# Inverse square roots of the ten norms moved from GpSimd `pow` to a ScalarE Sqrt followed by a VectorE reciprocal

A Trainium2 kernel in raw Bass, reviewed for correctness before it was run.

## The reference

~~~python
import math
import jax, jax.numpy as jnp
from jax import lax
import numpy as np
D_MODEL = 1024
BATCH = 1
SEQ = 256
DEPTH = 2
DEC_BATCH = 8
DEC_SEQ = 1
PAST_LEN = 1024
PAGE_SIZE = 128
N_MIXERS = 2
N_CONV_LAYERS = (DEPTH + 1) // 2
N_ATTN_LAYERS = DEPTH // 2
PLE_DIM = 256
EPS = 1e-6
D_CONV = D_MODEL
CONV_WIDTH = 31
N_HEADS = 16
QK_NOPE_DIM = 64
QK_ROPE_DIM = 32
V_HEAD_DIM = 64
Q_LORA = 384
KV_LORA = 256
ROPE_THETA = 10000.0
ATTN_SCALE = 1.0 / math.sqrt(QK_NOPE_DIM + QK_ROPE_DIM)
Q_BLOCK = 128
N_GROUPS = 4
EXPERTS_PER_GROUP = 8
N_EXPERTS = N_GROUPS * EXPERTS_PER_GROUP
TOP_K = 2
D_EXPERT = 256
kernel_name = "hybrid_conv_mla_hmoe_decode_step"
def rmsnorm(x, g):
    xf = x.astype(jnp.float32)
    y = xf * lax.rsqrt(jnp.mean(xf * xf, axis=-1, keepdims=True) + EPS)
    return (y * g.astype(jnp.float32)).astype(x.dtype)
def layernorm(x, g, b):
    xf = x.astype(jnp.float32)
    mu = jnp.mean(xf, axis=-1, keepdims=True)
    var = jnp.mean(jnp.square(xf - mu), axis=-1, keepdims=True)
    y = (xf - mu) * lax.rsqrt(var + EPS) * g.astype(jnp.float32) + b.astype(jnp.float32)
    return y.astype(x.dtype)
def rope(x, pos):
    half = QK_ROPE_DIM // 2
    inv_freq = jnp.power(jnp.float32(ROPE_THETA), -jnp.arange(half, dtype=jnp.float32) / half)
    ang = pos.astype(jnp.float32)[:, None] * inv_freq[None, :]
    ang = ang.reshape(ang.shape[:1] + (1,) * (x.ndim - 3) + (half,))
    cos, sin = jnp.cos(ang), jnp.sin(ang)
    xf = x.astype(jnp.float32)
    x1, x2 = xf[..., :half], xf[..., half:]
    return jnp.concatenate([x1 * cos - x2 * sin, x1 * sin + x2 * cos], axis=-1).astype(x.dtype)
def conformer_conv(h, buf, w_pw1, b_pw1, w_dw, b_dw, ln_g, ln_b, w_pw2):
    u = h @ w_pw1 + b_pw1
    u = u[..., :D_CONV] * jax.nn.sigmoid(u[..., D_CONV:])
    full = jnp.concatenate([buf.astype(u.dtype), u], axis=1)
    z = lax.conv_general_dilated(
        full, w_dw[:, None, :].astype(u.dtype), (1,), 'VALID',
        dimension_numbers=('NWC', 'WIO', 'NWC'), feature_group_count=D_CONV) + b_dw
    z = jax.nn.silu(layernorm(z, ln_g, ln_b))
    return z @ w_pw2, full[:, -(CONV_WIDTH - 1):]
def latent_attend(q_lat, q_pe, c_kv, k_pe, mask):
    s = (jnp.einsum('bqhl,bkl->bhqk', q_lat, c_kv)
         + jnp.einsum('bqhr,bkr->bhqk', q_pe, k_pe)).astype(jnp.float32) * ATTN_SCALE
    s = jnp.where(mask[None, None], s, -jnp.inf)
    p = jax.nn.softmax(s, axis=-1).astype(c_kv.dtype)
    return jnp.einsum('bhqk,bkl->bqhl', p, c_kv)
def mla_mixer(h, pos, past_ckv, past_kpe, w_dq, g_q, w_uq, w_dkv, g_kv, w_uk, w_uv, w_o):
    B, T, _ = h.shape
    c_q = rmsnorm(h @ w_dq, g_q)
    q = (c_q @ w_uq).reshape(B, T, N_HEADS, QK_NOPE_DIM + QK_ROPE_DIM)
    q_pe = rope(q[..., QK_NOPE_DIM:], pos)
    q_lat = jnp.einsum('bthn,lhn->bthl', q[..., :QK_NOPE_DIM], w_uk)
    kv = h @ w_dkv
    c_kv = rmsnorm(kv[..., :KV_LORA], g_kv)
    k_pe = rope(kv[..., KV_LORA:], pos)
    if past_ckv is None:
        nb = T // Q_BLOCK
        qb_lat = q_lat.reshape(B, nb, Q_BLOCK, N_HEADS, KV_LORA).swapaxes(0, 1)
        qb_pe = q_pe.reshape(B, nb, Q_BLOCK, N_HEADS, QK_ROPE_DIM).swapaxes(0, 1)
        k_idx = jnp.arange(T)
        def block(args):
            b, ql, qp = args
            q_idx = b * Q_BLOCK + jnp.arange(Q_BLOCK)
            return latent_attend(ql, qp, c_kv, k_pe, k_idx[None, :] <= q_idx[:, None])
        o_lat = lax.map(block, (jnp.arange(nb), qb_lat, qb_pe))
        o_lat = o_lat.swapaxes(0, 1).reshape(B, T, N_HEADS, KV_LORA)
    else:
        P = past_ckv.shape[1]
        keys_ckv = jnp.concatenate([past_ckv.astype(c_kv.dtype), c_kv], axis=1)
        keys_kpe = jnp.concatenate([past_kpe.astype(k_pe.dtype), k_pe], axis=1)
        mask = jnp.arange(P + T)[None, :] <= P + jnp.arange(T)[:, None]
        o_lat = latent_attend(q_lat, q_pe, keys_ckv, keys_kpe, mask)
    o = jnp.einsum('bthl,lhv->bthv', o_lat, w_uv).reshape(B, T, N_HEADS * V_HEAD_DIM)
    return o @ w_o, c_kv, k_pe
def hier_moe(h, w_group, b_group, w_expert, b_expert, w_gate, w_up, w_down):
    B, T, _ = h.shape
    hf = h.astype(jnp.float32)
    g_prob = jax.nn.softmax(hf @ w_group.astype(jnp.float32) + b_group.astype(jnp.float32), axis=-1)
    grp = jnp.argmax(g_prob, axis=-1)
    g_w = jnp.take_along_axis(g_prob, grp[..., None], axis=-1)
    e_logits = (hf @ w_expert.astype(jnp.float32) + b_expert.astype(jnp.float32)).reshape(
        B, T, N_GROUPS, EXPERTS_PER_GROUP)
    e_in = jnp.take_along_axis(e_logits, grp[..., None, None], axis=2)[:, :, 0]
    top_w, top_i = lax.top_k(jax.nn.softmax(e_in, axis=-1), TOP_K)
    top_w = top_w / jnp.sum(top_w, axis=-1, keepdims=True)
    expert_id = grp[..., None] * EXPERTS_PER_GROUP + top_i
    gates = jnp.sum(jax.nn.one_hot(expert_id, N_EXPERTS, dtype=jnp.float32)
                    * (g_w * top_w)[..., None], axis=-2).astype(h.dtype)
    a = jnp.einsum('btd,edf->btef', h, w_gate)
    u = jnp.einsum('btd,edf->btef', h, w_up)
    return jnp.einsum('btef,efd->btd', jax.nn.silu(a) * u * gates[..., None], w_down)
def setup_inputs(seed: int = 0) -> dict:
    key = jax.random.key(seed)
    ks = jax.random.split(key, 36)
    f32 = jnp.float32
    def nrm(k, shape, scale):
        return scale * jax.random.normal(k, shape, f32)
    def gain(k, shape):
        return 1.0 + 0.05 * jax.random.normal(k, shape, f32)
    n_pages = PAST_LEN // PAGE_SIZE
    n_used = DEC_BATCH * n_pages
    n_pool = n_used + n_used // 4
    page_table = jax.random.permutation(ks[7], n_pool)[:n_used].reshape(DEC_BATCH, n_pages).astype(jnp.int32)
    R = QK_ROPE_DIM
    return {
        "x_prompt": nrm(ks[0], (BATCH, SEQ, D_MODEL), 1.0),
        "x_sample": nrm(ks[1], (DEC_BATCH, DEC_SEQ, D_MODEL), 1.0),
        "p_prompt": nrm(ks[2], (DEPTH, BATCH, SEQ, PLE_DIM), 1.0),
        "p_sample": nrm(ks[3], (DEPTH, DEC_BATCH, DEC_SEQ, PLE_DIM), 1.0),
        "state_conv": nrm(ks[4], (N_CONV_LAYERS, DEC_BATCH, CONV_WIDTH - 1, D_CONV), 0.5),
        "cache_ckv": nrm(ks[5], (n_pool, N_ATTN_LAYERS, PAGE_SIZE, KV_LORA), 1.0),
        "cache_kpe": nrm(ks[6], (n_pool, N_ATTN_LAYERS, PAGE_SIZE, R), 1.0),
        "page_table": page_table,
        "norm_mix": gain(ks[8], (DEPTH, D_MODEL)),
        "norm_ffn": gain(ks[9], (DEPTH, D_MODEL)),
        "norm_final": gain(ks[10], (D_MODEL,)),
        "conv_w_pw1": nrm(ks[11], (N_CONV_LAYERS, D_MODEL, 2 * D_CONV), D_MODEL ** -0.5),
        "conv_b_pw1": nrm(ks[12], (N_CONV_LAYERS, 2 * D_CONV), 0.02),
        "conv_w_dw": nrm(ks[13], (N_CONV_LAYERS, CONV_WIDTH, D_CONV), CONV_WIDTH ** -0.5),
        "conv_b_dw": nrm(ks[14], (N_CONV_LAYERS, D_CONV), 0.02),
        "conv_ln_g": gain(ks[15], (N_CONV_LAYERS, D_CONV)),
        "conv_ln_b": nrm(ks[16], (N_CONV_LAYERS, D_CONV), 0.02),
        "conv_w_pw2": nrm(ks[17], (N_CONV_LAYERS, D_CONV, D_MODEL), D_CONV ** -0.5),
        "mla_w_dq": nrm(ks[18], (N_ATTN_LAYERS, D_MODEL, Q_LORA), D_MODEL ** -0.5),
        "mla_g_q": gain(ks[19], (N_ATTN_LAYERS, Q_LORA)),
        "mla_w_uq": nrm(ks[20], (N_ATTN_LAYERS, Q_LORA, N_HEADS * (QK_NOPE_DIM + R)), Q_LORA ** -0.5),
        "mla_w_dkv": nrm(ks[21], (N_ATTN_LAYERS, D_MODEL, KV_LORA + R), D_MODEL ** -0.5),
        "mla_g_kv": gain(ks[22], (N_ATTN_LAYERS, KV_LORA)),
        "mla_w_uk": nrm(ks[23], (N_ATTN_LAYERS, KV_LORA, N_HEADS, QK_NOPE_DIM), KV_LORA ** -0.5),
        "mla_w_uv": nrm(ks[24], (N_ATTN_LAYERS, KV_LORA, N_HEADS, V_HEAD_DIM), KV_LORA ** -0.5),
        "mla_w_o": nrm(ks[25], (N_ATTN_LAYERS, N_HEADS * V_HEAD_DIM, D_MODEL), (N_HEADS * V_HEAD_DIM) ** -0.5),
        "moe_w_group": nrm(ks[26], (DEPTH, D_MODEL, N_GROUPS), D_MODEL ** -0.5),
        "moe_b_group": nrm(ks[27], (DEPTH, N_GROUPS), 0.01),
        "moe_w_expert": nrm(ks[28], (DEPTH, D_MODEL, N_EXPERTS), D_MODEL ** -0.5),
        "moe_b_expert": nrm(ks[29], (DEPTH, N_EXPERTS), 0.01),
        "moe_w_gate": nrm(ks[30], (DEPTH, N_EXPERTS, D_MODEL, D_EXPERT), D_MODEL ** -0.5),
        "moe_w_up": nrm(ks[31], (DEPTH, N_EXPERTS, D_MODEL, D_EXPERT), D_MODEL ** -0.5),
        "moe_w_down": nrm(ks[32], (DEPTH, N_EXPERTS, D_EXPERT, D_MODEL), D_EXPERT ** -0.5),
        "ple_w_in": nrm(ks[33], (DEPTH, PLE_DIM, D_MODEL), PLE_DIM ** -0.5),
        "ple_g": gain(ks[34], (DEPTH, D_MODEL)),
        "ple_w_gate": nrm(ks[35], (DEPTH, D_MODEL, D_MODEL), D_MODEL ** -0.5),
    }
def reference(x_prompt, x_sample, p_prompt, p_sample, state_conv, cache_ckv, cache_kpe, page_table,
              norm_mix, norm_ffn, norm_final,
              conv_w_pw1, conv_b_pw1, conv_w_dw, conv_b_dw, conv_ln_g, conv_ln_b, conv_w_pw2,
              mla_w_dq, mla_g_q, mla_w_uq, mla_w_dkv, mla_g_kv, mla_w_uk, mla_w_uv, mla_w_o,
              moe_w_group, moe_b_group, moe_w_expert, moe_b_expert, moe_w_gate, moe_w_up, moe_w_down,
              ple_w_in, ple_g, ple_w_gate):
    def run(x, p, pos, conv_bufs, past_fn):
        h = x
        new_conv, new_ckv, new_kpe = [], [], []
        for i in range(DEPTH):
            j = i // N_MIXERS
            hn = rmsnorm(h, norm_mix[i])
            if i % N_MIXERS == 0:
                mix, buf = conformer_conv(hn, conv_bufs[j], conv_w_pw1[j], conv_b_pw1[j], conv_w_dw[j],
                                          conv_b_dw[j], conv_ln_g[j], conv_ln_b[j], conv_w_pw2[j])
                new_conv.append(buf)
            else:
                past_ckv, past_kpe = past_fn(j)
                mix, c_kv, k_pe = mla_mixer(hn, pos, past_ckv, past_kpe, mla_w_dq[j], mla_g_q[j], mla_w_uq[j],
                                            mla_w_dkv[j], mla_g_kv[j], mla_w_uk[j], mla_w_uv[j], mla_w_o[j])
                new_ckv.append(c_kv)
                new_kpe.append(k_pe)
            h = h + mix
            h = h + hier_moe(rmsnorm(h, norm_ffn[i]), moe_w_group[i], moe_b_group[i], moe_w_expert[i],
                             moe_b_expert[i], moe_w_gate[i], moe_w_up[i], moe_w_down[i])
            h = h + (p[i] @ ple_w_in[i]) * jax.nn.sigmoid(rmsnorm(h, ple_g[i]) @ ple_w_gate[i])
        return rmsnorm(h, norm_final), jnp.stack(new_conv), jnp.stack(new_ckv), jnp.stack(new_kpe)
    pos_prompt = jnp.arange(x_prompt.shape[1], dtype=jnp.int32)
    zero_bufs = jnp.zeros((N_CONV_LAYERS, x_prompt.shape[0], CONV_WIDTH - 1, D_CONV), x_prompt.dtype)
    y_prompt, conv_state_prompt, ckv_prompt, kpe_prompt = run(
        x_prompt, p_prompt, pos_prompt, zero_bufs, lambda j: (None, None))
    n_seq = page_table.shape[0]
    pos_sample = PAST_LEN + jnp.arange(x_sample.shape[1], dtype=jnp.int32)
    def gather_past(j):
        ckv = cache_ckv[page_table, j].reshape(n_seq, -1, KV_LORA)
        kpe = cache_kpe[page_table, j].reshape(n_seq, -1, QK_ROPE_DIM)
        return ckv, kpe
    y_sample, conv_state_sample, ckv_sample, kpe_sample = run(
        x_sample, p_sample, pos_sample, state_conv, gather_past)
    return (y_prompt, y_sample, conv_state_prompt, conv_state_sample,
            ckv_prompt, kpe_prompt, ckv_sample, kpe_sample)
_drawn_inputs = setup_inputs
def setup_inputs(seed=0):
    import zlib
    import numpy as np
    out = dict(_drawn_inputs(seed))
    spreads = {}
    factors = {}
    for name, (base, spread) in spreads.items():
        noise = np.random.default_rng([zlib.crc32(name.encode()), seed]).standard_normal(out[name].shape)
        drawn = base * np.exp(spread * noise) if base else spread * noise
        out[name] = __import__('jax').numpy.asarray(drawn.astype(out[name].dtype))
    for name, factor in factors.items():
        out[name] = (out[name] * factor).astype(out[name].dtype)
    return out
~~~

## The kernel before

This version passed the check below.

Parts that the change does not touch are left out, as marked.

~~~python
from contextlib import ExitStack
import numpy as np
import concourse.bass as bass
from concourse import mybir
F32 = mybir.dt.float32
I32 = mybir.dt.int32
U32 = mybir.dt.uint32
ALU = mybir.AluOpType
ACT = mybir.ActivationFunctionType
AX = mybir.AxisListType
P = 128
D = 1024
KD = D // P
TP, TS = 256, 8
T = TP + TS
TILES = [(0, 128), (128, 128), (256, TS)]
EPS = 1e-6
CW = 31
E, G, EG = 32, 4, 8
F = 256
FK = F // P
NPAIR = 2 * T
W = 64
XCOLS = NPAIR + W
NXW = (T + W - 1) // W - 1
HALF = NPAIR // 2
NST = (NPAIR + P - 1) // P
PLE = 256
H, DN, DR, DV = 16, 64, 32, 64
QL, KL = 384, 256
KQ, KK = QL // P, KL // P
PAGES, PAGE = 8, 128
PAST = PAGES * PAGE
SCALE = float(1.0 / np.sqrt(DN + DR))
NEG = -1e30
BIG = 3e38
SLOT = 2048
NSLOT = 9
ARENA = 21760
C_ID, C_ONE, C_TRI, C_ROT, C_COS, C_SIN = 0, 128, 256, 384, 512, 512 + T
C_MASK = C_SIN + T
C_IOTA = C_MASK + 384
C_GRP = C_IOTA + NPAIR
C_W64 = C_GRP + E
C_ALL = C_W64 + NXW * E
VEC = [("norm_mix", 2 * KD), ("norm_ffn", 2 * KD), ("ple_g", 2 * KD), ("norm_final", KD), ("conv_ln_g", KD),
       ("conv_ln_b", KD), ("conv_b_dw", KD), ("conv_b_pw1", 2 * KD), ("mla_g_q", KQ), ("mla_g_kv", KK)]
VCOL, NVEC = {}, 0
# ... lines 49 to 53 left out
G_DQ = G_PLE0 + 5
G_DKV, G_UQ, G_UK, G_UV, G_WO = G_DQ + 2, G_DQ + 4, G_DQ + 7, G_DQ + 8, G_DQ + 9
G_MOE1 = G_WO + 4
G_PLE1 = G_MOE1 + 3 * E
NPIECE = G_PLE1 + 5
G_MOE, G_PLE = [G_MOE0, G_MOE1], [G_PLE0, G_PLE1]
NORMS = []
SQ = {}
_n = 0
for _name, _c in [("n0", 8), ("ln", 8), ("n1", 8), ("n2", 8), ("n3", 8), ("q", KQ), ("kv", KK), ("n4", 8), ("n5", 8),
                  ("n6", 8)]:
    NORMS.append(_name if _name != 'ln' else 'lnv')
    SQ[_name] = _n
    _n += _c
def constants():
# ... lines 69 to 73 left out
    for m in range(P):
        if m % DR < DR // 2:
            c[m + DR // 2, C_ROT + m] = -1
        else:
            c[m - DR // 2, C_ROT + m] = 1
    pos = np.concatenate([np.arange(TP), np.full(TS, PAST)]).astype(np.float32)
# ... lines 80 to 90 left out
def build(nc, a, out):
    with ExitStack() as ctx:
        def sb(name, shape, dt=F32):
            return ctx.enter_context(nc.sbuf_tensor(name, shape, dt))
        def sem(name):
            return ctx.enter_context(nc.semaphore(name))
        ring = sb("ring", [P, NSLOT, SLOT])
        cst = sb("cst", [P, C_ALL])
        hT = sb("hT", [P, KD, T])
        xnT = sb("xnT", [P, KD, T])
        sq = sb("sq", [P, KD, T])
        pT = sb("pT", [P, 2, 2, T])
        vt = sb("vt", [P, NVEC])
        wdw = sb("wdw", [P, CW * KD])
        wr = sb("wr", [P, 2, KD, G + E])
        br = sb("br", [P, 2, G + E])
        rstd = sb("rstd", [P, T])
        pages = sb("pages", [1, TS * PAGES], I32)
        arena = sb("arena", [P, ARENA])
        bank = [ctx.enter_context(nc.psum_tensor(f"bank{i}", [P, 512], F32)) for i in range(8)]
        def place(at, *shape):
# ... lines 112 to 133 left out
        xe, q = place(q, 3, KD, W)
        hid, q = place(q, 3, FK, W)
        sg, q = place(q, 3, FK, W)
        rt = {}
        for name, n in (("L", G + E), ("gl8", 8), ("gmx", 8), ("em", E), ("G32", E), ("emx", 8), ("M1", E), ("M2", E),
                        ("M", E), ("pos", E), ("ex", 5), ("eidx", 2), ("gidx", 1), ("gsum", 1), ("den", 1), ("w1", 1),
                        ("w2", 1), ("slot1", 1), ("slot2", 1)):
            rt[name] = sb("rt_" + name, [P, 3, n])
        gix = sb("gix", [P, 3, 8], U32)
        eix = sb("eix", [P, 3, 8], U32)
        cnt = sb("cnt", [P, E])
        incl = sb("incl", [P, E])
        off = sb("off", [P, E])
        most = sb("most", [P, 1])
        offI = sb("offI", [P, E], I32)
        mostI = sb("mostI", [P, 1], I32)
        xst = sb("xst", [P, NXW, E])
        xfl = sb("xfl", [P, NXW, E])
        xstI = sb("xstI", [P, NXW, E], I32)
        tiny = sb("tiny", [P, 2])
        minus_half = sb("minus_half", [P, 1])
        sgp, q = place(q_xe, 2, T)
        tgp, q = place(q, 2, T)
        qnT, q = place(0, KD, T)
        qpeT, q = place(q, 4, T)
        oT, q = place(q, KD, T)
        wukT = oT.rearrange("p a b -> p (a b)")[:, 0:KD * KL].rearrange("p (a b) -> p a b", a=KD)
        ckvT, q = place(q, KK, T)
        kpeT, q = place(q, T)
        ckR, q = place(q, KL)
        qlat, q = place(q, KK, TS, H)
        olat, q = place(q, KK, H, TS)
        qps, q = place(q, TS, H)
        b0 = q
        knT, q = place(b0, KD, TP)
        V, q = place(q, 2, H * DV)
        b1 = q
        sS, q = place(q, 2, 384)
        pr, q = place(q, 2, 384)
        PT, q = place(q, 4, 384)
        b2 = q
# ... lines 175 to 184 left out
        kr, q2 = place(q2, T)
        rtmp, q2 = place(q2, 2, T)
        cqT, q2 = place(q2, KQ, T)
        assert q2 <= b2
        stat, q = place(q, 8 * H)
        sstat = stat[:, 6 * H:8 * H]
        assert q <= ARENA, q
        CKT = [x[:].rearrange("p a b -> p (a b)")[:, 0:KK * PAST].rearrange("p (g k t) -> p g k t", g=PAGES, k=KK)
               for x in (xnT, sq)]
        ident = cst[:, C_ID:C_ID + P]
        ones = cst[:, C_ONE:C_ONE + P]
        tri = cst[:, C_TRI:C_TRI + P]
        full = [sem(f"bank_full{i}") for i in range(8)]
        free = [sem(f"bank_free{i}") for i in range(8)]
        w_in = [sem(f"w_in{i}") for i in range(NSLOT)]
        s_cst, s_x, s_vec, s_dw, s_st, s_p, s_wr, s_pg = (sem("in_" + n) for n in
                                                         ("cst", "x", "vec", "dw", "st", "p", "wr", "pages"))
        s_uk = sem("in_ukT")
        s_sq = sem("squares")
        s_xn = sem("xn_chunks")
        s_rs = sem("inverse_roots")
        s_dve = sem("dve_steps")
        s_act = sem("act_steps")
        s_pl = sem("pool_steps")
        s_cv = sem("conv_steps")
        s_z = sem("conv_chunks")
        s_zc = sem("centred_chunks")
        s_zn = sem("normed_chunks")
        s_zs = sem("silu_chunks")
        s_zero = sem("pads_zeroed")
        s_pad = sem("window_pad_zeroed")
        s_ex = sem("router_exp")
        s_pre = sem("router_diffs")
        s_hot = sem("pair_masks")
        s_w = sem("pair_gates")
        s_slot = sem("pair_slots")
        s_S = sem("selection")
        s_SG = sem("gated_selection")
        s_off = sem("offsets")
        s_xe = sem("window_in")
        s_gu = sem("gate_up_done")
# ... lines 226 to 279 left out
        def _(pe):
# ... lines 281 to 287 left out
            def chunk(key, n, lhs, rhs, cols=T, wait=None):
# ... lines 289 to 293 left out
                t.then_inc(is_full(key), 1)
            sum_squares("n0", sq, KD, SQ["n0"])
            for c in range(KD):
                for kind in range(2):
# ... lines 298 to 305 left out
            chunk("lnm", KD, lambda k: ones, lambda k: zT[:, k, :], wait=lambda k: pe.wait_ge(s_z, k + 1))
            sum_squares("lnv", sq, KD, SQ["ln"])
            for m in range(KD):
                g = G_PW2 + m // 2
                w = slot(g).rearrange("p (k f) -> p k f", k=KD)
                landed(pe, g)
                chunk(("pw2", m), KD, lambda k: w[:, k, (m % 2) * P:(m % 2 + 1) * P], lambda k: xnT[:, k, :],
                      wait=(lambda k: pe.wait_ge(s_zs, k + 1)) if m == 0 else None)
            sum_squares("n1", sq, KD, SQ["n1"])
            def moe(l, norm):
                ps = open_bank(pe, ("router", l))
# ... lines 317 to 332 left out
                M = rt["M"]
                for i, (t0, n) in enumerate(TILES):
                    for b in range(i + 1):
                        m = TILES[b][1]
                        mm(ps[0:n, i * E:(i + 1) * E], (tri if b == i else ones)[0:m, 0:n], M[0:m, b, :],
                           start=(b == 0), stop=(b == i))
                for b in range(3):
# ... lines 340 to 458 left out
            def embed(l, norm):
                pe.wait_ge(s_p, 16)
                win = slot(G_PLE[l]).rearrange("p (k f) -> p k f", k=2)
                for m in range(KD):
# ... lines 463 to 465 left out
                    chunk(("pg", l, m), KD, lambda k: w[:, k, (m % 2) * P:(m % 2 + 1) * P], lambda k: xnT[:, k, :],
                          wait=(lambda k: pe.wait_ge(s_xn, KD * norm + k + 1)) if m == 0 else None)
                    landed(pe, G_PLE[l])
                    chunk(("pin", l, m), 2, lambda k: win[:, k, m * P:(m + 1) * P], lambda k: pT[:, l, k, :])
            moe(0, 1)
            sum_squares("n2", sq, KD, SQ["n2"])
            embed(0, 2)
            sum_squares("n3", sq, KD, SQ["n3"])
            def dkv(k):
                return slot(G_DKV + k // 4)[:, 0:4 * (KL + P)].rearrange("p (k f) -> p k f", k=4)[:, k % 4, :]
# ... lines 476 to 479 left out
            for m in range(KQ):
                chunk(("cq", m), KD, lambda k: dq(k)[:, m * P:(m + 1) * P], lambda k: xnT[:, k, :],
                      wait=(lambda k: pe.wait_ge(s_xn, KD * 3 + k + 1)) if m == 0 else None)
            for m in range(KK):
                chunk(("kv", m), KD, lambda k: dkv(k)[:, m * P:(m + 1) * P], lambda k: xnT[:, k, :])
            chunk("kpe", KD, lambda k: dkv(k)[:, KL:KL + P], lambda k: xnT[:, k, :])
            sum_squares("q", sq, KQ, SQ["q"])
            sum_squares("kv", sq[:, KQ:KQ + KK, :], KK, SQ["kv"])
            freed(pe, "kpe")
            chunk("krot", 1, lambda k: cst[:, C_ROT:C_ROT + P], lambda k: kr)
# ... lines 490 to 492 left out
            for c in range(4):
                chunk(("qp", c), KQ, lambda k: uq[k][:, H * DN + c * P:H * DN + (c + 1) * P], lambda k: cqT[:, k, :],
                      wait=(lambda k: pe.wait_ge(s_cq, k + 1)) if c == 0 else None)
            for c in range(4):
                for m in (2 * c, 2 * c + 1):
# ... lines 498 to 504 left out
            for c in range(KD):
                chunk(("kn", c), KK, lambda k: uk[:, k, c * P:(c + 1) * P], lambda k: ckvT[:, k, 0:TP], cols=TP,
                      wait=(lambda k: pe.wait_ge(s_ck, k + 1)) if c == 0 else None)
            for i in range(2):
                for hf in range(2):
# ... lines 510 to 569 left out
            def sample_scores(b):
# ... lines 571 to 575 left out
                for q2 in range(3):
                    ps = open_bank(pe, ("ss", b, q2))
                    n = 512 if q2 < 2 else 1
                    for k in range(KK):
                        mm(ps[0:H, 0:n], qlat[:, k, b, :],
                           CKT[b % 2][:, 4 * q2:4 * q2 + 4, k, :] if q2 < 2 else ckvT[:, k, TP + b:TP + b + 1],
                           start=(k == 0), stop=False)
                    t = mm(ps[0:H, 0:n], qps[0:DR, b, :],
                           KPT[0:DR, b % 2, q2 * 512:(q2 + 1) * 512] if q2 < 2 else kpeT[0:DR, TP + b:TP + b + 1],
                           start=False, stop=True)
                    t.then_inc(is_full(("ss", b, q2)), 1)
# ... lines 587 to 624 left out
            for m in range(KD):
# ... lines 626 to 628 left out
                chunk(("wo", m), KD, lambda k: w[:, k, (m % 2) * P:(m % 2 + 1) * P], lambda k: oT[:, k, :])
            sum_squares("n4", sq, KD, SQ["n4"])
            moe(1, 4)
            sum_squares("n5", sq, KD, SQ["n5"])
            embed(1, 5)
            sum_squares("n6", sq, KD, SQ["n6"])
        v, s = nc.vector, nc.scalar
        def vcol(name, k):
            return vt[:, VCOL[name] + k:VCOL[name] + k + 1]
        @block.vector
        def _(dve):
            steps = [0]
            def step(ins):
                steps[0] += 1
                ins.then_inc(s_dve, 1)
                dve.wait_ge(s_dve, steps[0])
            def inverse_root(key, n):
                ps = arrive(dve, key)
                v.tensor_scalar(rstd[:], ps[:, 0:T], 1.0 / n, EPS, ALU.mult, ALU.add).then_inc(is_free(key), 1)
                dve.wait_ge(s_rs, NORMS.index(key) + 1)
            def norm(key, gain, col):
                inverse_root(key, D)
                for k in range(KD):
                    v.scalar_tensor_tensor(out=xnT[:, k, :], in0=hT[:, k, :], scalar=vcol(gain, col + k), in1=rstd[:],
                                           op0=ALU.mult, op1=ALU.mult).then_inc(s_xn, 1)
            def add_to_h(key, k):
                ps = arrive(dve, key)
                v.tensor_tensor(hT[:, k, :], hT[:, k, :], ps[:, 0:T], ALU.add).then_inc(is_free(key), 1)
            dve.wait_ge(s_x, 16)
            dve.wait_ge(s_vec, 16)
            norm("n0", "norm_mix", 0)
            dve.wait_ge(s_dw, 16)
            dve.wait_ge(s_st, 16)
            dve.wait_ge(s_zero, 1)
            cv = 0
            tap = wdw[:].rearrange("p (j k) -> p k j", k=KD)
            for c2 in range(KD // 2):
                for c in (2 * c2, 2 * c2 + 1):
                    key = ("pw1", 0, c)
                    ps = arrive(dve, key)
                    freed(dve, ("pw1", 1, c))
# ... lines 670 to 687 left out
                for c in (2 * c2, 2 * c2 + 1):
                    dve.wait_ge(s_cv, cv)
                    step(v.tensor_tensor(ctmp, stT[:, c, :, :], tap[:, c, :].unsqueeze(1).to_broadcast([P, TS, CW]),
                                         ALU.mult))
                    step(v.reduce_sum(zT[:, c, TP:T], ctmp, AX.X))
# ... lines 693 to 698 left out
            for k in range(KD):
                v.tensor_tensor(zT[:, k, :], zT[:, k, :], mu, ALU.subtract).then_inc(s_zc, 1)
            inverse_root("lnv", D)
            for k in range(KD):
                v.tensor_tensor(zT[:, k, :], zT[:, k, :], rstd[:], ALU.mult).then_inc(s_zn, 1)
            for m in range(KD):
                add_to_h(("pw2", m), m)
            for m in range(KD):
                freed(dve, ("pw2", m))
            norm("n1", "norm_ffn", 0)
            def route(l):
                L, gl8, gmx, em, G32, emx, M1, M2, M, pos, ex, eidx, gidx, gsum, den, w1, w2, slot1, slot2 = (
                    rt[n] for n in ("L", "gl8", "gmx", "em", "G32", "emx", "M1", "M2", "M", "pos", "ex", "eidx", "gidx",
                                    "gsum", "den", "w1", "w2", "slot1", "slot2"))
                iota = cst[:, C_IOTA:C_IOTA + NPAIR]
                n3 = G + E
                key = ("router", l)
                ps = arrive(dve, key)
                dve.wait_ge(s_wr, 32)
                dve.wait_ge(s_zero, 4)
                step(v.tensor_tensor(L[:, 0:2, :], ps[:, 0:2 * n3].rearrange("p (i e) -> p i e", i=2),
                                     br[:, l, :].unsqueeze(1).to_broadcast([P, 2, n3]), ALU.add))
                v.tensor_tensor(L[0:TS, 2, :], ps[0:TS, 2 * n3:3 * n3], br[0:TS, l, :], ALU.add)\
                 .then_inc(is_free(key), 1)
                freed(dve, key)
# ... lines 724 to 730 left out
                step(v.tensor_copy(gidx[:], gix[:, :, 0:1]))
                step(v.tensor_tensor(G32[:], cst[:, C_GRP:C_GRP + E].unsqueeze(1).to_broadcast([P, 3, E]),
                                     gidx[:].to_broadcast([P, 3, E]), ALU.is_equal))
                step(v.tensor_tensor(em[:], L[:, :, G:n3], G32[:], ALU.mult))
                step(v.tensor_scalar(pos[:], G32[:], BIG, -BIG, ALU.mult, ALU.add))
                step(v.tensor_tensor(em[:], em[:], pos[:], ALU.add))
# ... lines 737 to 742 left out
                step(v.tensor_copy(eidx[:], eix[:, :, 0:2]))
                io = cst[:, C_IOTA:C_IOTA + E].unsqueeze(1).to_broadcast([P, 3, E])
                v.tensor_tensor(M1[:], io, eidx[:, :, 0:1].to_broadcast([P, 3, E]), ALU.is_equal)
                step(v.tensor_tensor(M2[:], io, eidx[:, :, 1:2].to_broadcast([P, 3, E]), ALU.is_equal))
                v.tensor_tensor(M[:], M1[:], M2[:], ALU.add).then_inc(s_hot, 1)
                v.tensor_tensor(ex[:, :, 0:G], gl8[:, :, 0:G], gmx[:, :, 0:1].to_broadcast([P, 3, G]), ALU.subtract)
                v.tensor_tensor(ex[:, :, G:G + 1], emx[:, :, 1:2], emx[:, :, 0:1], ALU.subtract).then_inc(s_pre, 1)
                key = ("rank", l)
# ... lines 751 to 754 left out
                step(v.tensor_tensor(pos[:, 0:2, :], ps[:, 0:2 * E].rearrange("p (i e) -> p i e", i=2),
                                     off[:].unsqueeze(1).to_broadcast([P, 2, E]), ALU.add))
                v.tensor_tensor(pos[0:TS, 2, :], ps[0:TS, 2 * E:3 * E], off[0:TS, :], ALU.add)\
                 .then_inc(is_free(key), 1)
# ... lines 759 to 771 left out
                step(v.tensor_tensor(den[:], den[:], gsum[:], ALU.mult))
                step(v.reciprocal(w1[:], den[:]))
                v.tensor_tensor(w2[:], w1[:], ex[:, :, G:G + 1], ALU.mult).then_inc(s_w, 1)
                step(v.tensor_copy(offI[:], off[:]))
# ... lines 776 to 778 left out
                def wide(x):
                    return x[:].unsqueeze(1).to_broadcast([P, NXW, E])
                step(v.tensor_tensor(xfl[:], wide(cnt), w64, ALU.is_gt))
                step(v.tensor_tensor(xst[:], wide(off), w64, ALU.add))
# ... lines 783 to 857 left out
            moe(0)
            norm("n2", "ple_g", 0)
            embed(0)
            norm("n3", "norm_mix", KD)
            for m in range(KQ):
                ps = arrive(dve, ("cq", m))
                v.tensor_copy(cqr[:, m, :], ps[:, 0:T]).then_inc(is_free(("cq", m)), 1)
            for m in range(KK):
                ps = arrive(dve, ("kv", m))
                v.tensor_copy(kvr[:, m, :], ps[:, 0:T]).then_inc(is_free(("kv", m)), 1)
            for m in range(KQ):
                freed(dve, ("cq", m))
            for m in range(KK):
                freed(dve, ("kv", m))
            inverse_root("q", QL)
            for k in range(KQ):
                v.scalar_tensor_tensor(out=cqT[:, k, :], in0=cqr[:, k, :], scalar=vcol("mla_g_q", k), in1=rstd[:],
                                       op0=ALU.mult, op1=ALU.mult).then_inc(s_cq, 1)
            dve.wait_ge(s_cq, KQ)
            inverse_root("kv", KL)
            for k in range(KK):
                v.scalar_tensor_tensor(out=ckvT[:, k, :], in0=kvr[:, k, :], scalar=vcol("mla_g_kv", k), in1=rstd[:],
                                       op0=ALU.mult, op1=ALU.mult).then_inc(s_ck, 1)
            cos, sin = cst[:, C_COS:C_COS + T], cst[:, C_SIN:C_SIN + T]
# ... lines 882 to 921 left out
            def head_norm(h):
                dve.wait_ge(s_pe, h + 1)
                step(v.reciprocal(rinv[:, 2 * h:2 * h + 2], esum[:, 2 * h:2 * h + 2]))
                v.tensor_scalar(pr[:, h % 2, 0:P], pr[:, h % 2, 0:P], rinv[:, 2 * h:2 * h + 1], None, ALU.mult)
                v.tensor_scalar(pr[:, h % 2, P:384], pr[:, h % 2, P:384], rinv[:, 2 * h + 1:2 * h + 2], None,
# ... lines 927 to 940 left out
            for b in range(TS):
# ... lines 942 to 944 left out
                dve.wait_ge(t_pe, b + 1)
                step(v.reciprocal(sstat[0:H, 16 + b:17 + b], sstat[0:H, 8 + b:9 + b]))
                v.tensor_scalar(pp[0:H, :], pp[0:H, :], sstat[0:H, 16 + b:17 + b], None, ALU.mult).then_inc(t_pn, 1)
                key = ("sp", b)
# ... lines 949 to 960 left out
            for m in range(KD):
                freed(dve, ("wo", m))
            norm("n4", "norm_ffn", KD)
            dve.wait_ge(s_done, 32 + 64)
            moe(1)
            norm("n5", "ple_g", KD)
            embed(1)
            norm("n6", "norm_final", 0)
        @block.scalar
        def _(act):
            act.dma_start(hT[:], a["xT"]).then_inc(s_x, 16)
            act.dma_start(cst[:], a["constants"]).then_inc(s_cst, 16)
            act.dma_start(vt[:], a["vectors"]).then_inc(s_vec, 16)
            act.dma_start(wdw[:], a["tapsT"]).then_inc(s_dw, 16)
            act.dma_start(stT[:, :, :, 0:CW - 1], a["stateT"]).then_inc(s_st, 16)
            act.dma_start(pT[:], a["pT"]).then_inc(s_p, 16)
            act.dma_start(wr[:], a["w_router"]).then_inc(s_wr, 16)
            act.dma_start(br[:], a["b_router"]).then_inc(s_wr, 16)
            def squares(name, src, n, ready, at=0):
                for k in range(n):
                    ready(k)
                    s.activation(sq[:, at + k, :], src[:, k, :], ACT.Square).then_inc(s_sq, 1)
            def h_ready(key):
                return lambda k: freed(act, key + (k,))
            squares("n0", hT, KD, lambda k: act.wait_ge(s_x, 16))
            act.wait_ge(s_vec, 16)
            for c in range(KD):
                key = ("pw1", 1, c)
                ps = arrive(act, key)
                if c >= 2:
                    freed(act, ("pw1", 0, c - 2))
                s.activation(sgu[:, c % 2, :], ps[:, 0:T], ACT.Sigmoid, bias=vcol("conv_b_pw1", KD + c))\
                 .then_inc(is_free(key), 1)
            squares("ln", zT, KD, lambda k: act.wait_ge(s_zc, k + 1))
            for k in range(KD):
                act.wait_ge(s_zn, k + 1)
                s.activation(xnT[:, k, :], zT[:, k, :], ACT.Silu, bias=vcol("conv_ln_b", k),
                             scale=vcol("conv_ln_g", k)).then_inc(s_zs, 1)
            squares("n1", hT, KD, h_ready(("pw2",)))
            def moe(l):
                ex = rt["ex"]
                for i, (t0, n) in enumerate(TILES):
                    for hf in range(2):
                        key = ("row", l, i, hf)
                        ps = arrive(act, key)
                        s.copy(XR[0:n, i, hf * 512:(hf + 1) * 512], ps[0:n, :]).then_inc(is_free(key), 1)
                act.wait_ge(s_pre, l + 1)
                s.activation(ex[:], ex[:], ACT.Exp).then_inc(s_ex, 1)
                for hf in range(2):
                    for k in range(0, KD, 2):
                        key = ("xg", l, hf, k)
                        ps = arrive(act, key)
                        s.copy(XGT[:, k, hf * HALF:(hf + 1) * HALF], ps[:, 0:HALF]).then_inc(is_free(key), 1)
                act.wait_ge(s_off, l + 1)
                eb = E * l
                def window_out(it, j):
                    e = 3 * it + j
                    at = act.value_load(offI[0:1, bass.ds(e, 1)], min_val=0, max_val=NPAIR)
                    act.wait_ge(s_dn, e + (eb + 1))
                    if not isinstance(e, int) or e + eb:
# ... lines 1021 to 1023 left out
                def body(it, j):
# ... lines 1025 to 1030 left out
                    if j == 0:
                        if not isinstance(it, int) or it:
                            window_out(it - 1, 2)
                    else:
                        window_out(it, j - 1)
                experts(act, body)
# ... lines 1037 to 1039 left out
                    act.wait_ge(s_hid, eb + E)
                    s.copy(tiny[0:1, 0:1], cst[0:1, 0:1]).then_inc(x_out[l], 1)
                    with act.Fori(0, E) as e:
                        for q in range(NXW):
                            at = act.value_load(xstI[0:1, q, bass.ds(e, 1)], min_val=0, max_val=NPAIR)
                            act.wait_ge(x_gu[l], NXW * e + (q + 1))
                            s.activation(sg[:, 0, :, :], bank[0][:, 0:FK * W].rearrange("p (m w) -> p m w", m=FK),
                                         ACT.Silu).then_inc(x_sg[l], 1)
                            act.wait_ge(x_dn[l], NXW * e + (q + 1))
                            act.wait_ge(x_out[l], NXW * e + (q + 1))
                            s.copy(OutT[:, :, bass.ds(at, W)], bank[3][:, :].rearrange("p (m w) -> p m w", m=KD))\
                             .then_inc(x_out[l], 1)
                    act.wait_ge(x_out[l], NXW * E + 1)
                s.copy(tiny[0:1, 1:2], cst[0:1, 0:1]).then_inc(s_mo, 1)
                for i in range(NST):
                    n = min(P, NPAIR - i * P)
                    key = ("or", l, i, 0)
                    ps = arrive(act, key)
                    s.copy(OutR[0:n, i, 0:512], ps[0:n, :]).then_inc(is_free(key), 1)
                squares("n2" if l == 0 else "n5", hT, KD, h_ready(("mo", l)))
            def embed(l):
                for m in range(KD):
                    key = ("pg", l, m)
                    ps = arrive(act, key)
                    if m >= 2:
                        freed(act, ("pin", l, m - 2))
                    s.activation(sgp[:, m % 2, :], ps[:, 0:T], ACT.Sigmoid).then_inc(is_free(key), 1)
            act.wait_ge(s_done, 32)
            moe(0)
            embed(0)
            squares("n3", hT, KD, lambda k: act.wait_ge(s_ple, k + 1))
            ps = arrive(act, "kpe")
            squares("q", cqr, KQ, lambda k: freed(act, ("cq", k)))
            squares("kv", kvr, KK, lambda k: freed(act, ("kv", k)), at=KQ)
            s.copy(kr, ps[:, 0:T]).then_inc(is_free("kpe"), 1)
            for c in range(4):
                ps = arrive(act, ("qp", c))
                s.copy(qpr[:, c, :], ps[:, 0:T]).then_inc(is_free(("qp", c)), 1)
            for m in range(KD):
                ps = arrive(act, ("qn", m))
                s.copy(qnT[:, m, :], ps[:, 0:T]).then_inc(is_free(("qn", m)), 1)
            for i in range(2):
                for hf in range(2):
                    ps = arrive(act, ("V", i, hf))
                    s.copy(V[:, i, hf * 512:(hf + 1) * 512], ps[:, :]).then_inc(is_free(("V", i, hf)), 1)
            ps = arrive(act, "ckr")
            s.copy(ckR[0:TS, :], ps[0:TS, 0:KL]).then_inc(is_free("ckr"), 1)
            nmx = stat[:, 0:2 * H]
            esum = stat[:, 2 * H:4 * H]
            def head_exp(h):
                act.wait_ge(s_ng, h + 1)
                if h >= 2:
                    arrive(act, ("pt", h - 2))
                s.activation(pr[:, h % 2, 0:P], sS[:, h % 2, 0:P], ACT.Exp, bias=nmx[:, 2 * h:2 * h + 1],
                             accum_out=esum[:, 2 * h:2 * h + 1])
# ... lines 1095 to 1103 left out
                    head_exp(i)
                if i >= 1:
                    head_weights(i - 1)
            arrive(act, ("o", KD - 1))
            freed(act, "ckr")
            act.dma_start(CN[0:1, :, :], ckR[0:TS, :]).then_inc(s_cn, 16)
            for b in range(TS):
                if b:
                    act.wait_ge(t_pe, b)
                for q2 in range(3):
                    key = ("ss", b, q2)
                    ps = arrive(act, key)
                    n = 512 if q2 < 2 else 1
                    s.mul(sc[0:H, q2 * 512:q2 * 512 + n], ps[0:H, 0:n], SCALE).then_inc(is_free(key), 1)
                act.wait_ge(t_ng, b + 1)
                if b:
                    arrive(act, ("sp", b - 1))
                s.activation(pp[0:H, :], sc[0:H, :], ACT.Exp, bias=sstat[0:H, b:b + 1],
                             accum_out=sstat[0:H, 8 + b:9 + b]).then_inc(t_pe, 1)
            squares("n4", hT, KD, h_ready(("wo",)))
            act.wait_ge(s_done, 32 + 64)
            moe(1)
            embed(1)
            squares("n6", hT, KD, lambda k: act.wait_ge(s_ple, KD + k + 1))
        def expert_weights(l, e, c):
            w = a[("moe_w_gate", "moe_w_up", "moe_w_down")[c]][l][bass.ds(e, 1)]
            if c < 2:
                return w.rearrange("o (p k) f -> p (o k f)", k=KD)
            return w.rearrange("o (k p) f -> p (o k) f", k=FK)
        @block.gpsimd
        def _(pool):
            g = nc.gpsimd
            pool.dma_start(pages[:], a["page_table"]).then_inc(s_pg, 16)
            g.memset(uT[:, :, 0:CW - 1], 0.0).then_inc(s_zero, 1)
            g.memset(minus_half[:], -0.5).then_inc(s_zero, 1)
            g.memset(rt["L"][:], 0.0).then_inc(s_zero, 1)
            g.memset(rt["pos"][:], 0.0).then_inc(s_zero, 1)
            g.memset(rt["gl8"][:], -BIG).then_inc(s_zero, 1)
            def inverse_root(key):
                freed(pool, key)
                g.tensor_tensor(rstd[:], rstd[:], minus_half[:].to_broadcast([P, T]), ALU.pow).then_inc(s_rs, 1)
            pool.wait_ge(s_zero, 2)
            inverse_root("n0")
            freed(pool, ("pw1", 0, KD - 1))
            pool.dma_start(out["csp"], uT[:, :, TP:TP + CW - 1]).then_inc(s_done, 16)
            pool.dma_start(out["css"], stT[:, :, :, 1:CW]).then_inc(s_done, 16)
            inverse_root("lnv")
            inverse_root("n1")
            made = [0]
            def step(ins):
                made[0] += 1
                ins.then_inc(s_pl, 1)
                pool.wait_ge(s_pl, made[0])
            def moe(l):
                arrive(pool, ("router", l))
                pool.wait_ge(s_done, 32 + 64 * l)
                g.memset(XGT[:, :, NPAIR:XCOLS], 0.0).then_inc(s_pad, 1)
                pool.wait_ge(s_w, l + 1)
                tmp = Gm.rearrange("p a b -> p (a b)")[:, 0:NPAIR]
                for i, (t0, n) in enumerate(TILES):
                    iota = cst[0:n, C_IOTA:C_IOTA + NPAIR]
                    step(g.tensor_scalar(SG[0:n, i, :], iota, rt["slot1"][0:n, i, :], rt["w1"][0:n, i, :],
                                         ALU.is_equal, ALU.mult))
                    step(g.tensor_scalar(tmp[0:n, :], iota, rt["slot2"][0:n, i, :], rt["w2"][0:n, i, :],
                                         ALU.is_equal, ALU.mult))
                    g.tensor_tensor(SG[0:n, i, :], SG[0:n, i, :], tmp[0:n, :], ALU.add).then_inc(s_SG, 1)
                    pool.wait_ge(s_SG, 3 * l + i + 1)
                pool.wait_ge(s_off, l + 1)
                with pool.If(pool.value_load(mostI[0:1, 0:1], min_val=0, max_val=NPAIR) > W):
                    with pool.Fori(0, E) as e:
                        pool.wait_ge(x_out[l], NXW * e + 1)
                        for c, name in enumerate(("moe_w_gate", "moe_w_up", "moe_w_down")):
                            pool.dma_start(exw[:, c, :] if c < 2 else exw[:, c, :].rearrange("p (k f) -> p k f", k=FK),
                                           expert_weights(l, e, c)).then_inc(x_w[l], 16)
            def load_cache(b):
                if b >= 2:
                    arrive(pool, ("sv", b - 2))
                with pool.Fori(0, PAGES) as n:
                    pg = pool.value_load(pages[0:1, bass.ds(n + b * PAGES, 1)], min_val=0,
                                         max_val=a["cache_ckv"].shape[0] - 1)
                    for name, dst in (("cache_ckv", CK[:, b % 2, bass.ds(n * KL, KL)]),
                                      ("cache_ckvT", CKT[b % 2][:, bass.ds(n, 1), :, :]
                                       .rearrange("p g k t -> p (g k t)")),
                                      ("cache_kpeT", KPT[0:DR, b % 2, bass.ds(n * PAGE, PAGE)])):
                        pool.dma_start(dst, a[name][bass.ds(pg, 1)].rearrange("o p f -> p (o f)"))\
                            .then_inc(s_ckin[b % 2], 16)
            moe(0)
            arrive(pool, ("mo", 0, KD - 1))
            pool.wait_ge(s_pg, 16)
            inverse_root("n2")
            inverse_root("n3")
            inverse_root("q")
            inverse_root("kv")
            pool.dma_start(wukT, a["ukT"]).then_inc(s_uk, 16)
            arrive(pool, "kpe")
            arrive(pool, "kv")
            load_cache(0)
            load_cache(1)
            pool.wait_ge(s_ck, KK)
            pool.dma_start(out["ckv_p"], ckvT[:, :, 0:TP]).then_inc(s_done, 16)
            pool.dma_start(out["ckv_s"], ckvT[:, :, TP:T]).then_inc(s_done, 16)
            pool.wait_ge(s_kpe, 1)
            pool.dma_start(out["kpe_p"], kpeT[0:DR, 0:TP]).then_inc(s_done, 16)
            pool.dma_start(out["kpe_s"], kpeT[0:DR, TP:T]).then_inc(s_done, 16)
            for b in range(2, TS):
                load_cache(b)
            inverse_root("n4")
            moe(1)
            inverse_root("n5")
            inverse_root("n6")
        @block.sync
        def _(sp):
            last = {}
            for c in range(KD):
                last[G_PW1 + c] = ("pw1", c % 2, 2 * (c // 2) + 1)
            for i in range(4):
                last[G_PW2 + i] = ("pw2", 2 * i + 1)
                last[G_WO + i] = ("wo", 2 * i + 1)
                for l in range(2):
                    last[G_PLE[l] + 1 + i] = ("pg", l, 2 * i + 1)
            for l in range(2):
                last[G_PLE[l]] = ("pin", l, KD - 1)
            for i in range(2):
                last[G_DQ + i] = ("cq", KQ - 1)
                last[G_DKV + i] = "kpe"
            for k in range(KQ):
                last[G_UQ + k] = ("qn", KD - 1)
            last[G_UK] = ("kn", KD - 1)
            last[G_UV] = "so"
            def used_up(g):
# ... lines 1234 to 1236 left out
                if g in last:
                    b, u = taken[last[g]]
                    sp.wait_ge(full[b], u + 1)
                else:
                    l = int(g >= G_MOE1)
                    e, c = divmod(g - G_MOE[l], 3)
                    sp.wait_ge(s_gu if c < 2 else s_dn, E * l + e + 1)
            def fill(g):
                used_up(g)
                at = g - (3 * E if g > G_MOE0 else 0) - (3 * E if g > G_MOE1 else 0)
                sp.dma_start(slot(g), a["stream"][at]).then_inc(w_in[g % NSLOT], 16)
            def expert(l, it, j):
                e = 3 * it + j
                for c in range(3):
                    g = G_MOE[l] + 3 * j + c
                    if isinstance(it, int):
                        used_up(g + NSLOT * it)
                    else:
                        sp.wait_ge(s_gu if c < 2 else s_dn, e + (E * l - 2))
                    d = slot(g) if c < 2 else slot(g).rearrange("p (k f) -> p k f", k=FK)
                    sp.dma_start(d, expert_weights(l, e, c)).then_inc(w_in[g % NSLOT], 16)
            for g in range(G_MOE0):
# ... lines 1259 to 1317 left out
_OUTS = {"y_p": (P, KD, TP), "y_s": (P, KD, TS), "csp": (P, KD, CW - 1), "css": (P, KD, TS, CW - 1),
         "ckv_p": (P, KK, TP), "kpe_p": (DR, TP), "ckv_s": (P, KK, TS), "kpe_s": (DR, TS)}
def kernel(**inputs):
# ... lines 1321 to 1324 left out
    a = {n: nc.dram_tensor("in_" + n, x.shape, mybir.dt.from_np(x.dtype), kind="ExternalInput").ap()
         for n, x in arrays.items()}
    out = {n: nc.dram_tensor("out_" + n, shape, F32, kind="ExternalOutput").ap() for n, shape in _OUTS.items()}
# ... lines 1328 to 1336 left out
~~~

## The change

Each norm needs 1/sqrt(mean + eps) over a [128, 264] tile. The earlier version had GpSimd raise `rstd` to the power -0.5. The new version has ScalarE take the square root in place and VectorE invert it, which frees GpSimd from the norm path and drops the `minus_half` constant. The handshake is kept: VectorE writes `rstd` and frees the bank, the helper engine signals `s_rs`, and VectorE continues.

~~~diff
--- before.py
+++ after.py
@@ -150,9 +150,8 @@
         xst = sb("xst", [P, NXW, E])
         xfl = sb("xfl", [P, NXW, E])
         xstI = sb("xstI", [P, NXW, E], I32)
         tiny = sb("tiny", [P, 2])
-        minus_half = sb("minus_half", [P, 1])
         sgp, q = place(q_xe, 2, T)
         tgp, q = place(q, 2, T)
         qnT, q = place(0, KD, T)
         qpeT, q = place(q, 4, T)
@@ -201,9 +200,9 @@
                                                          ("cst", "x", "vec", "dw", "st", "p", "wr", "pages"))
         s_uk = sem("in_ukT")
         s_sq = sem("squares")
         s_xn = sem("xn_chunks")
-        s_rs = sem("inverse_roots")
+        s_rs = sem("roots")
         s_dve = sem("dve_steps")
         s_act = sem("act_steps")
         s_pl = sem("pool_steps")
         s_cv = sem("conv_steps")
@@ -645,8 +644,9 @@
             def inverse_root(key, n):
                 ps = arrive(dve, key)
                 v.tensor_scalar(rstd[:], ps[:, 0:T], 1.0 / n, EPS, ALU.mult, ALU.add).then_inc(is_free(key), 1)
                 dve.wait_ge(s_rs, NORMS.index(key) + 1)
+                step(v.reciprocal(rstd[:], rstd[:]))
             def norm(key, gain, col):
                 inverse_root(key, D)
                 for k in range(KD):
                     v.scalar_tensor_tensor(out=xnT[:, k, :], in0=hT[:, k, :], scalar=vcol(gain, col + k), in1=rstd[:],
@@ -979,11 +979,15 @@
             def squares(name, src, n, ready, at=0):
                 for k in range(n):
                     ready(k)
                     s.activation(sq[:, at + k, :], src[:, k, :], ACT.Square).then_inc(s_sq, 1)
+            def root(key):
+                freed(act, key)
+                s.activation(rstd[:], rstd[:], ACT.Sqrt).then_inc(s_rs, 1)
             def h_ready(key):
                 return lambda k: freed(act, key + (k,))
             squares("n0", hT, KD, lambda k: act.wait_ge(s_x, 16))
+            root("n0")
             act.wait_ge(s_vec, 16)
             for c in range(KD):
                 key = ("pw1", 1, c)
                 ps = arrive(act, key)
@@ -991,13 +995,15 @@
                     freed(act, ("pw1", 0, c - 2))
                 s.activation(sgu[:, c % 2, :], ps[:, 0:T], ACT.Sigmoid, bias=vcol("conv_b_pw1", KD + c))\
                  .then_inc(is_free(key), 1)
             squares("ln", zT, KD, lambda k: act.wait_ge(s_zc, k + 1))
+            root("lnv")
             for k in range(KD):
                 act.wait_ge(s_zn, k + 1)
                 s.activation(xnT[:, k, :], zT[:, k, :], ACT.Silu, bias=vcol("conv_ln_b", k),
                              scale=vcol("conv_ln_g", k)).then_inc(s_zs, 1)
             squares("n1", hT, KD, h_ready(("pw2",)))
+            root("n1")
             def moe(l):
                 ex = rt["ex"]
                 for i, (t0, n) in enumerate(TILES):
                     for hf in range(2):
@@ -1056,8 +1062,9 @@
                     key = ("or", l, i, 0)
                     ps = arrive(act, key)
                     s.copy(OutR[0:n, i, 0:512], ps[0:n, :]).then_inc(is_free(key), 1)
                 squares("n2" if l == 0 else "n5", hT, KD, h_ready(("mo", l)))
+                root("n2" if l == 0 else "n5")
             def embed(l):
                 for m in range(KD):
                     key = ("pg", l, m)
                     ps = arrive(act, key)
@@ -1070,8 +1077,10 @@
             squares("n3", hT, KD, lambda k: act.wait_ge(s_ple, k + 1))
             ps = arrive(act, "kpe")
             squares("q", cqr, KQ, lambda k: freed(act, ("cq", k)))
             squares("kv", kvr, KK, lambda k: freed(act, ("kv", k)), at=KQ)
+            root("q")
+            root("kv")
             s.copy(kr, ps[:, 0:T]).then_inc(is_free("kpe"), 1)
             for c in range(4):
                 ps = arrive(act, ("qp", c))
                 s.copy(qpr[:, c, :], ps[:, 0:T]).then_inc(is_free(("qp", c)), 1)
@@ -1120,8 +1129,9 @@
                     arrive(act, ("sp", b - 1))
                 s.activation(pp[0:H, :], sc[0:H, :], ACT.Exp, bias=sstat[0:H, b:b + 1],
                              accum_out=sstat[0:H, 8 + b:9 + b]).then_inc(t_pe, 1)
             squares("n4", hT, KD, h_ready(("wo",)))
+            root("n4")
             act.wait_ge(s_done, 32 + 64)
             moe(1)
             embed(1)
             squares("n6", hT, KD, lambda k: act.wait_ge(s_ple, KD + k + 1))
@@ -1134,22 +1144,14 @@
         def _(pool):
             g = nc.gpsimd
             pool.dma_start(pages[:], a["page_table"]).then_inc(s_pg, 16)
             g.memset(uT[:, :, 0:CW - 1], 0.0).then_inc(s_zero, 1)
-            g.memset(minus_half[:], -0.5).then_inc(s_zero, 1)
             g.memset(rt["L"][:], 0.0).then_inc(s_zero, 1)
             g.memset(rt["pos"][:], 0.0).then_inc(s_zero, 1)
             g.memset(rt["gl8"][:], -BIG).then_inc(s_zero, 1)
-            def inverse_root(key):
-                freed(pool, key)
-                g.tensor_tensor(rstd[:], rstd[:], minus_half[:].to_broadcast([P, T]), ALU.pow).then_inc(s_rs, 1)
-            pool.wait_ge(s_zero, 2)
-            inverse_root("n0")
             freed(pool, ("pw1", 0, KD - 1))
             pool.dma_start(out["csp"], uT[:, :, TP:TP + CW - 1]).then_inc(s_done, 16)
             pool.dma_start(out["css"], stT[:, :, :, 1:CW]).then_inc(s_done, 16)
-            inverse_root("lnv")
-            inverse_root("n1")
             made = [0]
             def step(ins):
                 made[0] += 1
                 ins.then_inc(s_pl, 1)
@@ -1189,12 +1191,8 @@
                             .then_inc(s_ckin[b % 2], 16)
             moe(0)
             arrive(pool, ("mo", 0, KD - 1))
             pool.wait_ge(s_pg, 16)
-            inverse_root("n2")
-            inverse_root("n3")
-            inverse_root("q")
-            inverse_root("kv")
             pool.dma_start(wukT, a["ukT"]).then_inc(s_uk, 16)
             arrive(pool, "kpe")
             arrive(pool, "kv")
             load_cache(0)
@@ -1206,12 +1204,9 @@
             pool.dma_start(out["kpe_p"], kpeT[0:DR, 0:TP]).then_inc(s_done, 16)
             pool.dma_start(out["kpe_s"], kpeT[0:DR, TP:T]).then_inc(s_done, 16)
             for b in range(2, TS):
                 load_cache(b)
-            inverse_root("n4")
             moe(1)
-            inverse_root("n5")
-            inverse_root("n6")
         @block.sync
         def _(sp):
             last = {}
             for c in range(KD):
~~~

## The check

The check is the build for the chip, then a run in the instruction-level simulator with its race detector on. The run must end, and the outputs must be finite and agree with the reference within bounds. The ways it can end:

A. it passes
B. a data race: two accesses to the same memory (SBUF, PSUM or DRAM) that nothing orders, a PSUM bank conflict among them
C. a semaphore race: a wait that different increments can meet, or an increment or clear that is not ordered with a wait and can change what the wait sees
D. deadlock or hang: instructions wait on each other for ever, whether the build finds the cycle, the simulator stops, or the run times out
E. NaN or inf turns up in an output or on the way
F. wrong values: finite, but they differ from the reference by more than the check allows
G. a read of memory that was never written or still holds another tile's data, or an access out of bounds
H. the build refuses the kernel: no space, an operand or instruction that the hardware rules do not allow, or a check of the builder such as low-precision accumulation
I. the chip stops the program with an error

## The review, before the run

**Handshake of one norm.** VectorE writes `rstd` with `v.tensor_scalar(rstd[:], ps[:, 0:T], ...).then_inc(is_free(key), 1)`. ScalarE passes `freed(act, key)`, runs Sqrt in place and increments `s_rs`. VectorE waits on `dve.wait_ge(s_rs, NORMS.index(key) + 1)`, then runs `step(v.reciprocal(rstd[:], rstd[:]))`. The `step` wait is needed. The Trainium skill's page on VectorE says a later Vector instruction can read stale data from an earlier one without a semaphore. This chain is sound, and all of `rstd` is written before it is read.

**Count of `s_rs`, the doubtful place.** The wait is absolute, so ScalarE must call `root` for every entry of `NORMS`: n0, lnv, n1, n2, n3, q, kv, n4, n5, n6. Thresholds run from 1 to 10. The removed GpSimd code had ten `inverse_root` calls.

The new ScalarE calls, in order:
- `root("n0")`, `root("lnv")` and `root("n1")` bring `s_rs` to 1, 2 and 3.
- The end of `moe(0)` calls root with "n2", giving 4.
- `embed(0)` is shown in full and calls none.
- `squares("n3", ...)` is followed directly by `ps = arrive(act, "kpe")`, with no root between.
- Then come `root("q")`, `root("kv")`, `root("n4")` and the n5 call inside `moe(1)`.
- `squares("n6", ...)` ends the ScalarE program with no root after it.

That is eight increments for ten waits. No other engine increments `s_rs` now, and the omitted lines are unchanged, so they cannot call the new function.

**What n3 does.**
- VectorE in `norm("n3", "norm_mix", KD)` frees the bank and waits for `s_rs >= 5`, but the value is 4.
- No n3 chunk of `xnT` is written, so `s_xn` stays at 24.
- TensorE's first ("cq", 0) matmul waits for `s_xn >= KD * 3 + k + 1`, which is 25.
- The "kpe" group comes after "cq" and "kv" on TensorE, so it never completes.
- ScalarE waits in `arrive(act, "kpe")`, before `root("q")`, so no late increment can stand in for the missing one.
- GpSimd waits in `arrive(pool, "kpe")`.

The cycle is closed. n6 would stop the same way at 9 or 10 even if n3 were repaired.

**Earlier points that might fail first.**
- n0, lnv, n1 and n2: each root follows its own squares, and TensorE's sum of squares needs nothing later from ScalarE. No cycle.
- `s_zero`: with the `minus_half` memset gone there are four increments (uT, L, pos, gl8). VectorE's visible waits are for 1 and 4. The first is still uT, and 4 now covers gl8 directly. An omitted wait for 5 would also hang.
- Removed GpSimd waits: `moe(0)` still begins with `arrive(pool, ("router", l))`, which follows n1. The cache loads still wait on "kpe" and "kv".
- The `wukT` load can now start right after `arrive(pool, ("mo", 0, KD - 1))`, during `embed(0)`. It writes arena columns 3168 to 5216. `sgp` and `tgp` sit at `q_xe`, whose value is not shown; after the large expert buffers it should lie well above that range. This is the only credible race ahead of the hang.
- Reuse of `rstd`: the next write is by VectorE after its own reads, as before. ScalarE touches it only after that write frees the bank.
- Build: Sqrt and reciprocal on [128, 264] fp32 SBUF tiles are ordinary operands. `freed(act, key)` uses the same bookkeeping as `freed(pool, key)`.
- Numerics: the inputs to Sqrt are mean squares plus 1e-6. The ScalarE page itself recommends Sqrt with VectorE's reciprocal, so accuracy is not a worry.

**Least trust:** the ScalarE line after `squares("n3", ...)`, where the fifth increment of `s_rs` should be.

A 1%, B 3%, C 1%, D 93%, E 0.5%, F 0.5%, G 0.5%, H 0.5%, I 0%.

Forecast: D

## The result

The version deadlocked.

~~~text
DeadlockException: Deadlock detected!
simulate(): machine quiescent with 52 timeline(s) still parked — deadlock:
  core 0 I-1694: parked on DeviceAcquire { device: Engine { engine: PE, component: WAIT_STAGE }, role: OTHER, parts: DeviceParts { mask: 65535, mode: 0 } }
  core 0 I-1694: parked on SemWait { wait: SyncWait { sync_type: semaphore, id: 135, ant_name: Some("xn_chunks"), wait_mode: sem_ge_imm, wait_value: Some(25), wait_reg: None }, receive_overhead_ns: 29 }
  core 0 I-1696: parked on DeviceAcquire { device: Engine { engine: PE, component: WAIT_STAGE }, role: OTHER, parts: DeviceParts { mask: 65535, mode: 0 } }
  core 0 I-1698: parked on DeviceAcquire { device: Engine { engine: PE, component: WAIT_STAGE }, role: OTHER, parts: DeviceParts { mask: 65535, mode: 0 } }
  core 0 I-1700: parked on DeviceAcquire { device: Engine { engine: PE, component: WAIT_STAGE }, role: OTHER, parts: DeviceParts { mask: 65535, mode: 0 } }
  core 0 I-1702: parked on DeviceAcquire { device: Engine { engine: PE, component: WAIT_STAGE }, role: OTHER, parts: DeviceParts { mask: 65535, mode: 0 } }
  core 0 I-1704: parked on DeviceAcquire { device: Engine { engine: PE, component: WAIT_STAGE }, role: OTHER, parts: DeviceParts { mask: 65535, mode: 0 } }
  core 0 I-1706: parked on DeviceAcquire { device: Engine { engine: PE, component: WAIT_STAGE }, role: OTHER, parts: DeviceParts { mask: 65535, mode: 0 } }
  core 0 I-1708: parked on DeviceAcquire { device: Engine { engine: PE, component: WAIT_STAGE }, role: OTHER, parts: DeviceParts { mask: 65535, mode: 0 } }
  core 0 I-1710: parked on DeviceAcquire { device: Engine { engine: PE, component: ISSUE_QUEUE }, role: OTHER, parts: DeviceParts { mask: 65535, mode: 0 } }
  core 0 I-5212: parked on SemWait { wait: SyncWait { sync_type: semaphore, id: 136, ant_name: Some("roots"), wait_mode: sem_ge_imm, wait_value: Some(5), wait_reg: None }, receive_overhead_ns: 7 }
  core 0 I-5214: parked on DeviceAcquire { device: Engine { engine: DVE, component: WAIT_STAGE }, role: OTHER, parts: DeviceParts { mask: 65535, mode: 0 } }
  core 0 I-5215: parked on DeviceAcquire { device: Engine { engine: DVE, component: WAIT_STAGE }, role: OTHER, parts: DeviceParts { mask: 65535, mode: 0 } }
  core 0 I-5216: parked on DeviceAcquire { device: Engine { engine: DVE, component: WAIT_STAGE }, role: OTHER, parts: DeviceParts { mask: 65535, mode: 0 } }
  core 0 I-5217: parked on DeviceAcquire { device: Engine { engine: DVE, component: WAIT_STAGE }, role: OTHER, parts: DeviceParts { mask: 65535, mode: 0 } }
[cut]
~~~

## The repair

A later version passed the same check. Against the failing version:

~~~diff
--- before.py
+++ after.py
@@ -1069,18 +1069,19 @@
                     key = ("pg", l, m)
                     ps = arrive(act, key)
                     if m >= 2:
                         freed(act, ("pin", l, m - 2))
                     s.activation(sgp[:, m % 2, :], ps[:, 0:T], ACT.Sigmoid).then_inc(is_free(key), 1)
             act.wait_ge(s_done, 32)
             moe(0)
             embed(0)
             squares("n3", hT, KD, lambda k: act.wait_ge(s_ple, k + 1))
+            root("n3")
             ps = arrive(act, "kpe")
             squares("q", cqr, KQ, lambda k: freed(act, ("cq", k)))
             squares("kv", kvr, KK, lambda k: freed(act, ("kv", k)), at=KQ)
             root("q")
             root("kv")
             s.copy(kr, ps[:, 0:T]).then_inc(is_free("kpe"), 1)
             for c in range(4):
                 ps = arrive(act, ("qp", c))
                 s.copy(qpr[:, c, :], ps[:, 0:T]).then_inc(is_free(("qp", c)), 1)
@@ -1129,18 +1130,19 @@
                     arrive(act, ("sp", b - 1))
                 s.activation(pp[0:H, :], sc[0:H, :], ACT.Exp, bias=sstat[0:H, b:b + 1],
                              accum_out=sstat[0:H, 8 + b:9 + b]).then_inc(t_pe, 1)
             squares("n4", hT, KD, h_ready(("wo",)))
             root("n4")
             act.wait_ge(s_done, 32 + 64)
             moe(1)
             embed(1)
             squares("n6", hT, KD, lambda k: act.wait_ge(s_ple, KD + k + 1))
+            root("n6")
         def expert_weights(l, e, c):
             w = a[("moe_w_gate", "moe_w_up", "moe_w_down")[c]][l][bass.ds(e, 1)]
             if c < 2:
                 return w.rearrange("o (p k) f -> p (o k f)", k=KD)
             return w.rearrange("o (k p) f -> p (o k) f", k=FK)
         @block.gpsimd
         def _(pool):
             g = nc.gpsimd
             pool.dma_start(pages[:], a["page_table"]).then_inc(s_pg, 16)
~~~

## Which parts matter

Each of these was run through the same check:

- only the part of the repair at lines 1078 to 1078 (from `ps = arrive(act, "kpe")`) of the failing version: deadlocked, as before
- only the part of the repair at lines 1138 to 1138 (from `def expert_weights(l, e, c):`) of the failing version: deadlocked, as before

## Why

**The fault.** The wait for each root is absolute: `dve.wait_ge(s_rs, NORMS.index(key) + 1)`. `NORMS` holds n0, lnv, n1, n2, n3, q, kv, n4, n5, n6, so VectorE needs ten increments, in that order. The change deleted ten `inverse_root` calls from GpSimd. It put only eight `root` calls on ScalarE: n0, lnv, n1, n2 and n5 (one line in `moe`, which runs twice), q, kv and n4. No `root` of its own follows `squares("n3", ...)`, and none follows `squares("n6", ...)`.

**How the message comes about.**
1. After n0, lnv, n1 and n2, `s_rs` is 4. Three `norm` calls (n0, n1, n2) have each raised `s_xn` by 8, so it stands at 24.
2. VectorE enters `norm("n3", "norm_mix", KD)`. It writes `rstd`, frees the bank, and waits for index 4 plus 1. This is the parked wait on "roots" with value 5. The eight n3 increments of `s_xn` come after it in VectorE's code.
3. On TensorE the `("cq", m)` groups come before `chunk("kpe", ...)`. The matmul with m = 0 and k = 0 waits for `KD * 3 + k + 1` = 25. This is the parked wait on "xn_chunks" with value 25.
4. On ScalarE `ps = arrive(act, "kpe")` follows the n3 squares, and `root("q")` comes after it. The next increment of `s_rs` in its code therefore lies behind a bank that TensorE has not filled.

VectorE waits for ScalarE's increment, ScalarE for TensorE's "kpe" group, and TensorE for VectorE's n3 chunks. The excerpt prints the VectorE and TensorE waits. ScalarE's wait is read from the code, since the output is cut.

**The repair.** `root("n3")`, placed before `arrive(act, "kpe")`, supplies the fifth increment. It first passes `freed(act, key)`, so it reads `rstd` only after VectorE has written it. `root("n6")` supplies the tenth. Together they make ten increments for ten waits. Both roots are computed where the norm needs them, so this is a cure and not a silencing of the check.

The part runs show that both lines are needed.
- With only the n3 line the run still deadlocked. By the code `s_rs` then reaches 9 and `norm("n6", "norm_final", 0)` waits for 10.
- With only the n6 line the run still deadlocked. By the code n3 still stops at 4 of 5, and ScalarE never reaches the new line.

The repair consists of these two lines alone. The `reciprocal`, the removal of `minus_half` and the earlier start of the `wukT` load stay as they were, and the repaired version passed with them.

**Not settled.** The messages of the two part runs are not printed, so the places where they stopped come from counting. A `root("n3")` placed after `arrive(act, "kpe")` would, by the code, leave the cycle closed; not run.

## On a chip

By the code the same waits would hang a chip, because no engine ever makes the fifth increment of `s_rs`. The Trainium skill's page "Debugging Trainium Hangs" names an unsatisfiable set of semaphore waits as a cause of kernel hangs and describes the execution timeout that follows. No chip run is shown.

## The review in hindsight

The review was right in both letter and cause. The deciding step was to list ScalarE's `root` calls in program order against `NORMS` and arrive at "eight increments for ten waits". It then followed n3 through TensorE and ScalarE, and its thresholds 5 and 25 are the two that the tool printed.

One sentence is loose: "n6 would stop the same way at 9 or 10 even if n3 were repaired." The count is definite. With n3 repaired, nine increments have been made and the wait is for 10. The n3-only run did deadlock, as the sentence predicted.

The side doubts about `s_zero` and the earlier `wukT` load raised nothing in the repaired version, which passed the same check without touching either.

## What to carry to other kernels

When a signalling step moves from one engine to another, write the list of waits beside the list of new increments and match them one to one; here ten deleted calls became eight. With absolute thresholds one missing increment leaves the count one short at every later wait when its own signal arrives, and another step's increment could then meet that wait instead. Check also where each increment stands in the new engine's program: an increment behind a wait that depends on it can never arrive. After finding one missing signal, finish the count, since repairing only one of the two here still deadlocked.
